# A change to a kernel

A Trainium2 kernel in Tile for eight cores. Each change is traced through the code before it is run; then its result is given, and at the end why.

## The inputs

From the reference program:

~~~python
D_MODEL = 1024
BATCH = 1
SEQ = 1024
DEPTH = 1
CHUNK = 64
D_MIX = D_MODEL
D_POOL = D_MIX // 2
POOL_WINDOWS = (2, 4, 8, 16)
N_POOL_GROUPS = len(POOL_WINDOWS)
POOL_GROUP = D_POOL // N_POOL_GROUPS
D_SGU = D_MIX - D_POOL
SGU_HEADS = 4
SGU_HEAD_DIM = D_SGU // SGU_HEADS
SGU_BLOCK = 128
D_IN = D_POOL + 2 * D_SGU
PEER_HEADS = 8
N_KEYS = 128
N_EXPERTS = N_KEYS * N_KEYS
PEER_TOPK = 16
D_QUERY = 256
D_HALF = D_QUERY // 2
PEER_TOKEN_BLOCK = 128
EPS = 1e-6
kernel_name = "hybrid_pool_sgu_peer_block"
_drawn_inputs = setup_float32
def setup_float32(seed: int = 0) -> dict:
    key = jax.random.key(0)
    ks = jax.random.split(key, 16)
    f32 = jnp.float32
    L, D = DEPTH, D_MODEL
    x = jax.random.normal(ks[0], (BATCH, SEQ, D), f32)
    norm1_g = 1.0 + 0.02 * jax.random.normal(ks[1], (L, D), f32)
    w_in = jax.random.normal(ks[2], (L, D, D_IN), f32) * D ** -0.5
    pool_w = jax.random.normal(ks[3], (L, N_POOL_GROUPS, POOL_GROUP, POOL_GROUP), f32) * POOL_GROUP ** -0.5
    pool_scale = 1.0 + 0.02 * jax.random.normal(ks[4], (L, D_POOL), f32)
    sgu_norm_g = 1.0 + 0.02 * jax.random.normal(ks[5], (L, D_SGU), f32)
    sgu_w = jax.random.normal(ks[6], (L, SGU_HEADS, SGU_BLOCK, SGU_BLOCK), f32) * SGU_BLOCK ** -0.5
    sgu_b = 1.0 + 0.02 * jax.random.normal(ks[7], (L, SGU_HEADS, SGU_BLOCK), f32)
    w_out = jax.random.normal(ks[8], (L, D_MIX, D), f32) * D_MIX ** -0.5
    norm2_g = 1.0 + 0.02 * jax.random.normal(ks[9], (L, D), f32)
    peer_wq = jax.random.normal(ks[10], (L, D, PEER_HEADS * D_QUERY), f32) * D ** -0.5
    peer_keys = jax.random.normal(ks[11], (L, 2, PEER_HEADS, N_KEYS, D_HALF), f32) * D_HALF ** -0.5
    peer_u = jax.random.normal(ks[12], (L, N_EXPERTS, D), f32) * D ** -0.5
    peer_v = jax.random.normal(ks[13], (L, N_EXPERTS, D), f32) * PEER_HEADS ** -0.5
    final_g = 1.0 + 0.02 * jax.random.normal(ks[14], (D,), f32)
    return {"x": x, "norm1_g": norm1_g, "w_in": w_in, "pool_w": pool_w,
            "pool_scale": pool_scale, "sgu_norm_g": sgu_norm_g, "sgu_w": sgu_w,
            "sgu_b": sgu_b, "w_out": w_out, "norm2_g": norm2_g, "peer_wq": peer_wq,
            "peer_keys": peer_keys, "peer_u": peer_u, "peer_v": peer_v,
            "final_g": final_g}
def setup_float32(seed=0):
    import zlib
    import numpy as np
    out = dict(_drawn_inputs(seed))
    spreads = {}
    factors = {'pool_scale': 11.663,
     'sgu_norm_g': 17.765,
     'sgu_b': 16.108,
     'norm2_g': 9.971,
     'final_g': 8.182}
    for name, (base, spread) in spreads.items():
        noise = np.random.default_rng([zlib.crc32(name.encode()), seed]).standard_normal(out[name].shape)
        drawn = base * np.exp(spread * noise) if base else spread * noise
        out[name] = __import__('jax').numpy.asarray(drawn.astype(out[name].dtype))
    for name, factor in factors.items():
        out[name] = (out[name] * factor).astype(out[name].dtype)
    return out
def setup_inputs():
    return {k: jnp.asarray(v).astype(jnp.bfloat16) for k, v in setup_float32(0).items()}
~~~

## The kernel

This version passes the check below. Parts that the changes do not touch are left out, as marked.

~~~python
# ... lines 1 to 3 stand in the diff
import concourse.tile as tile
from concourse import mybir
P = 128
ALL = [list(range(8))]
AF = mybir.ActivationFunctionType
OP = mybir.AluOpType
AX = mybir.AxisListType
F32 = mybir.dt.float32
BF = mybir.dt.bfloat16
I32 = mybir.dt.int32
NEG = -3.0e38
WINDOWS = (2, 4, 8, 16)
def input_shard_spec():
    c = ("core_a", "core_b", "hbm")
    return {"peer_wq": (None, None, c), "peer_keys": (None, None, c, None, None)}
def _bands():
    main = np.zeros((8, P, 4, P), np.float32)
    halo = np.zeros((8, 16, 4, P), np.float32)
    for c in range(8):
        for g, w in enumerate(WINDOWS):
            for t in range(P):
                pos = c * P + t
                n = min(pos + 1, w)
                for s in range(t - n + 1, t + 1):
                    if s >= 0:
                        main[c, s, g, t] += 1.0 / n
                    else:
                        halo[c, 16 + s, g, t] += 1.0 / n
                main[c, t, g, t] -= 1.0
    b = ml_dtypes.bfloat16
    return main.reshape(8, P, 512).astype(b), halo.reshape(8, 16, 512).astype(b)
def kernel(tc: tile.TileContext, ins: dict, outs: list) -> None:
    nc = tc.nc
    out = outs[0]
    b16 = ml_dtypes.bfloat16
    x = ins["x"][0]
    w_in, w_out, wq = ins["w_in"][0], ins["w_out"][0], ins["peer_wq"][0]
    u_tab, v_tab = ins["peer_u"][0], ins["peer_v"][0]
    band_np, halo_np = _bands()
    band_d = nc.inline_tensor(band_np, name="band_c")
    bhalo_d = nc.inline_tensor(halo_np, name="bhalo_c")
    ident_d = nc.inline_tensor(np.eye(P, dtype=np.float32).astype(b16), name="ident_c")
    iota_i_d = nc.inline_tensor(np.tile(np.arange(P, dtype=np.int32), (P, 1)), name="iotai_c")
    TB, GT = 16, 32
    NS = 32
    ND = P - NS
    iota_e_d = nc.inline_tensor(
        np.tile(np.repeat(np.arange(P, dtype=np.float32), TB), (P, 1)).astype(b16), name="iotae_c")
# ... lines 52 to 55 left out
                sel_np[r * 16 + a, s, s * 16 + a] = 1.0
    sel_d = nc.inline_tensor(sel_np.reshape(P, 8 * P).astype(b16), name="sel_c")
    pid = nc.sync.partition_id()
    with (
        tc.sbuf_pool(name="mem", bufs=1) as mem,
        tc.psum_pool(name="ps", bufs=2) as pp,
    ):
        sizes = {F32: 4, I32: 4, BF: 2}
        cursor = {"E1": 152 * 1024, "L1": 168 * 1024, "G": 190 * 1024}
        limit = {"E1": 190 * 1024, "L1": 184 * 1024, "G": 212832}
        def at(off, shape, dt, name):
            return mem.tile(shape, dt, name=name, offset=off)
        def in_(region, shape, dt, name):
            n = int(np.prod(shape[1:])) * sizes[dt]
            off = cursor[region]
            cursor[region] = off + (n + 31) // 32 * 32
            assert cursor[region] <= limit[region], (region, name)
            return mem.tile(shape, dt, name=name, offset=off)
        x_own = in_("E1", [P, 1024], BF, "x_own")
        x_halo = in_("E1", [16, 1024], BF, "x_halo")
        ident = in_("G", [P, P], BF, "ident")
        nc.sync.dma_start(out=ident[:], in_=ident_d[:, :])
        nc.sync.dma_start(out=x_own[:], in_=x[bass.ds(pid * P, P), :])
        nc.sync.dma_start(out=x_halo[:], in_=x[bass.ds((pid * P + 1008) % 1024, 16), :])
        vecs = in_("G", [24, P], BF, "vecs")
        nc.scalar.dma_start(out=vecs[0:8, :], in_=ins["norm1_g"][0].rearrange("(a b) -> a b", b=P))
        nc.scalar.dma_start(out=vecs[8:16, :], in_=ins["norm2_g"][0].rearrange("(a b) -> a b", b=P))
        nc.scalar.dma_start(out=vecs[16:20, :], in_=ins["pool_scale"][0].rearrange("(a b) -> a b", b=P))
        nc.scalar.dma_start(out=vecs[20:24, :], in_=ins["sgu_norm_g"][0].rearrange("(a b) -> a b", b=P))
        w_in_s = at(114688, [P, 8, 1536], BF, "w_in_s")
        for k in range(8):
            nc.sync.dma_start(out=w_in_s[:, k, :], in_=w_in[k * P:(k + 1) * P, :])
        band = in_("E1", [P, 512], BF, "band")
        bhalo = in_("E1", [16, 512], BF, "bhalo")
        nc.sync.dma_start(out=band[:], in_=band_d[bass.ds(pid, 1), :, :].rearrange("a p f -> (a p) f"))
        nc.sync.dma_start(out=bhalo[:], in_=bhalo_d[bass.ds(pid, 1), :, :].rearrange("a p f -> (a p) f"))
        pool_w = in_("E1", [P, 4, P], BF, "pool_w")
        nc.sync.dma_start(out=pool_w[:], in_=ins["pool_w"][0].rearrange("g c d -> c g d"))
        sgu_w = in_("E1", [P, 4, P], BF, "sgu_w")
        nc.sync.dma_start(out=sgu_w[:], in_=ins["sgu_w"][0].rearrange("h i j -> i h j"))
        sgu_b = in_("E1", [P, 512], BF, "sgu_b")
        nc.sync.dma_start(
            out=sgu_b[:], in_=ins["sgu_b"][0].rearrange("h i -> (h i)").unsqueeze(0).to_broadcast([P, 512]))
        w_out_s = at(139264, [P, 8, 1024], BF, "w_out_s")
        w_out_v = w_out.rearrange("(k p) n -> p k n", p=P)
        for k in range(0, 8, 2):
            nc.sync.dma_start(out=w_out_s[:, k:k + 2, :], in_=w_out_v[:, k:k + 2, :])
        xs = in_("E1", [P, 1024], BF, "xs")
        nc.sync.dma_start(out=xs[ND:P, :], in_=ins["norm2_g"][0].unsqueeze(0).to_broadcast([NS, 1024]))
        keys = in_("G", [P, 2, P], BF, "keys")
        nc.sync.dma_start(out=keys[:], in_=ins["peer_keys"][0, :, 0].rearrange("p k d -> k p d"))
        u_v = u_tab.rearrange("(c i p) d -> c p i d", c=8, p=P)[bass.ds(pid, 1)].rearrange("c p i d -> (c p) i d")
        u_h = [at(16384 * n, [P, 8, 1024], BF, f"u_s{n}") for n in range(2)]
        for i in range(0, 8, 2):
            nc.sync.dma_start(out=u_h[0][:, i:i + 2, :], in_=u_v[:, i:i + 2, :])
        iota_i = in_("G", [P, P], I32, "iota_i")
        mhalf = in_("G", [P, 1], F32, "mhalf")
        nc.gpsimd.memset(mhalf[:], -0.5)
        def rstd_of(ss, n, rows, nm, lo=0):
            ms = in_("G", [P, 1], F32, nm + "_ms")
            nc.vector.tensor_scalar(ms[lo:lo + rows, :], ss, 1.0 / n, 1e-6, OP.mult, OP.add)
            r = in_("G", [P, 1], F32, nm + "_r")
            nc.gpsimd.tensor_tensor(r[lo:lo + rows, :], ms[lo:lo + rows, :], mhalf[lo:lo + rows, :], OP.pow)
            return r[lo:lo + rows, :]
        warm = in_("E1", [P, 512], BF, "warm")
        nc.vector.memset(warm[:], 0.0)
        wg = in_("E1", [P, 1], F32, "wg")
        nc.scalar.activation(wg[:], warm[:, 0:1], AF.Gelu_apprx_tanh)
        for n in range(18):
            pw = pp.tile([P, 512], F32, name="pw", tag="g")
            nc.tensor.matmul(pw[:], warm[:, 0:P], warm[:], start=True, stop=True)
        pt = pp.tile([P, 1024], BF, name="pt", tag="tr")
        nc.tensor.transpose(pt[:, 0:24], vecs[:], ident[0:24, 0:24])
        vcol = in_("G", [P, 24], F32, "vcol")
        nc.vector.tensor_copy(vcol[:], pt[:, 0:24])
        g1, g2, psc, gsg = vcol[:, 0:8], vcol[:, 8:16], vcol[:, 16:20], vcol[:, 20:24]
        junk = in_("E1", [P, 1024], BF, "junk")
        ss1 = in_("E1", [P, 2], F32, "ss1")
        nc.scalar.activation(junk[:], x_own[:], AF.Square, accum_out=ss1[:, 0:1])
        nc.scalar.activation(junk[0:16, :], x_halo[:], AF.Square, accum_out=ss1[0:16, 1:2])
        r1 = rstd_of(ss1[:, 0:1], 1024.0, P, "n1")
        r1h = rstd_of(ss1[0:16, 1:2], 1024.0, 16, "n1h")
        xn = in_("E1", [P, 1024], BF, "xn")
        xnh = in_("E1", [16, 1024], BF, "xnh")
        nc.vector.tensor_scalar(xn[:], x_own[:], r1, None, OP.mult)
        nc.vector.tensor_scalar(xnh[:], x_halo[:], r1h, None, OP.mult)
        xnT = in_("E1", [P, 8, 144], BF, "xnT")
        pt = pp.tile([P, 1024], BF, name="pt", tag="tr")
        for k in range(8):
            nc.tensor.transpose(pt[:, k * P:(k + 1) * P], xn[:, k * P:(k + 1) * P], ident[:])
        for k in (0, 4):
            nc.vector.tensor_tensor(
                xnT[:, k:k + 4, 0:P], pt[:, k * P:(k + 4) * P].rearrange("p (k t) -> p k t", t=P),
                g1[:, k:k + 4].unsqueeze(2).to_broadcast([P, 4, P]), OP.mult)
        pt = pp.tile([P, 1024], BF, name="pt", tag="tr")
        for k in range(8):
            nc.tensor.transpose(pt[:, k * 16:(k + 1) * 16], xnh[:, k * P:(k + 1) * P], ident[0:16, 0:16])
        nc.vector.tensor_tensor(
            xnT[:, :, P:144], pt[:, 0:128].rearrange("p (k t) -> p k t", t=16),
            g1.unsqueeze(2).to_broadcast([P, 8, 16]), OP.mult)
        for n in range(6):
            pw = pp.tile([P, 512], F32, name="pw", tag="g")
            nc.tensor.matmul(pw[:], warm[:, 0:P], warm[:], start=True, stop=True)
        pa = pp.tile([P, 512], F32, name="pa", tag="a")
        pv = pp.tile([P, 512], F32, name="pv", tag="b")
        pu = pp.tile([P, 512], F32, name="pu", tag="a")
        ph = pp.tile([P, 512], F32, name="ph", tag="b")
        for k in range(8):
            st, sto = k == 0, k == 7
            nc.tensor.matmul(pv[:], xnT[:, k, 0:P], w_in_s[:, k, 1024:1536], start=st, stop=sto)
            nc.tensor.matmul(pa[:], xnT[:, k, 0:P], w_in_s[:, k, 0:512], start=st, stop=sto)
            nc.tensor.matmul(ph[0:16, :], xnT[:, k, P:144], w_in_s[:, k, 0:512], start=st, stop=sto)
        for n in range(4):
# ... lines 169 to 175 stand in the diff
        a_s = in_("E1", [P, 512], BF, "a_s")
        ah_s = in_("E1", [16, 512], BF, "ah_s")
        nc.vector.tensor_copy(a_s[:], pa[:])
        nc.vector.tensor_copy(ah_s[:], ph[0:16, :])
        uT = in_("E1", [P, 512], F32, "uT")
        nc.scalar.activation(uT[:], pu[:], AF.Gelu_apprx_tanh)
        abT = in_("E1", [P, 8, P], BF, "abT")
        pd = pp.tile([P, 512], F32, name="pd", tag="a")
        for g in range(4):
            sl = slice(g * P, (g + 1) * P)
            nc.tensor.matmul(pd[:, sl], a_s[:, sl], band[:, sl], start=True, stop=False)
            nc.tensor.matmul(pd[:, sl], ah_s[:, sl], bhalo[:, sl], start=False, stop=True)
        dT = in_("E1", [P, 512], BF, "dT")
        nc.scalar.copy(dT[:], pd[:])
        py = pp.tile([P, 512], F32, name="py", tag="b")
        for g in range(4):
            sl = slice(g * P, (g + 1) * P)
            nc.tensor.matmul(py[:, sl], pool_w[:, g, :], dT[:, sl], start=True, stop=True)
        nc.vector.tensor_tensor(
            abT[:, 0:4, :], py[:].rearrange("p (g t) -> p g t", t=P),
            psc.unsqueeze(2).to_broadcast([P, 4, P]), OP.mult)
        st6 = in_("E1", [P, 6], F32, "st6")
        mv = in_("E1", [P, 2], F32, "mv")
        nc.vector.bn_stats(st6[:], vg[:])
        nc.vector.bn_aggr(mv[:], st6[:])
        rv = rstd_of(mv[:, 1:2], 1.0, P, "nv")
        vn = in_("E1", [P, 512], BF, "vn")
        nc.vector.tensor_scalar(vn[:], vg[:], mv[:, 0:1], rv, OP.subtract, OP.mult)
        wsT = in_("E1", [P, 4, P], BF, "wsT")
        pt = pp.tile([P, 1024], BF, name="pt", tag="tr")
        for h in range(4):
            nc.tensor.transpose(pt[:, h * P:(h + 1) * P], sgu_w[:, h, :], ident[:])
        nc.vector.tensor_copy(wsT[:].rearrange("p h i -> p (h i)"), pt[:, 0:512])
        nc.vector.memset(wsT[64:128, :, 0:64], 0.0)
        pg = pp.tile([P, 512], F32, name="pg", tag="a")
        for h in range(4):
            sl = slice(h * P, (h + 1) * P)
            nc.tensor.matmul(pg[:, sl], vn[:, sl], wsT[:, h, :], start=True, stop=True)
        gt = in_("E1", [P, 512], F32, "gt")
        for h in range(4):
            sl = slice(h * P, (h + 1) * P)
            nc.vector.scalar_tensor_tensor(gt[:, sl], pg[:, sl], gsg[:, h:h + 1], sgu_b[:, sl], OP.mult, OP.add)
        nc.vector.tensor_tensor(abT[:, 4:8, :].rearrange("p h t -> p (h t)"), gt[:], uT[:], OP.mult)
        h_s = in_("G", [P, 1024], F32, "h_s")
        ss2 = in_("E1", [P, 2], F32, "ss2")
        ph0 = pp.tile([P, 512], F32, name="ph0", tag="a")
        ph1 = pp.tile([P, 512], F32, name="ph1", tag="b")
        for phn, n in ((ph0, 0), (ph1, 1)):
            for k in range(4):
                nc.tensor.matmul(phn[:], abT[:, k, :], w_out_s[:, k, n * 512:(n + 1) * 512], start=k == 0, stop=False)
        for phn, n in ((ph0, 0), (ph1, 1)):
            for k in range(4, 8):
                nc.tensor.matmul(phn[:], abT[:, k, :], w_out_s[:, k, n * 512:(n + 1) * 512], start=False, stop=k == 7)
        for n, phn in enumerate((ph0, ph1)):
            sl = slice(n * 512, (n + 1) * 512)
            nc.vector.tensor_tensor(h_s[:, sl], phn[:], x_own[:, sl], OP.add)
            nc.scalar.activation(junk[:, sl], h_s[:, sl], AF.Square, accum_out=ss2[:, n:n + 1])
        ss2t = in_("E1", [P, 1], F32, "ss2t")
        nc.vector.tensor_tensor(ss2t[:], ss2[:, 0:1], ss2[:, 1:2], OP.add)
        r2 = rstd_of(ss2t[:], 1024.0, P, "n2")
        xb = in_("E1", [P, 1024], BF, "xb")
        xbT = in_("G", [P, 8, P], BF, "xbT")
        pts = [pp.tile([P, 1024], BF, name="pt", tag="tr") for _ in range(2)]
        for n in range(2):
            sl = slice(n * 512, (n + 1) * 512)
            nc.vector.tensor_scalar(xb[:, sl], h_s[:, sl], r2, None, OP.mult)
            for k in range(4):
                nc.tensor.transpose(pts[n][:, k * P:(k + 1) * P], xb[:, (n * 4 + k) * P:(n * 4 + k + 1) * P], ident[:])
        nc.vector.tensor_tensor(
            xbT[:, 0:4, :], pts[0][:, 0:512].rearrange("p (k t) -> p k t", t=P),
            g2[:, 0:4].unsqueeze(2).to_broadcast([P, 4, P]), OP.mult)
        for k in range(4):
            nc.scalar.activation(xbT[:, 4 + k, :], pts[1][:, k * P:(k + 1) * P], AF.Copy, scale=g2[:, 4 + k:5 + k])
# ... lines 249 to 261 stand in the diff
        pt = pp.tile([P, 1024], BF, name="pt", tag="tr")
        for j in range(2):
            nc.tensor.transpose(pt[:, j * P:(j + 1) * P], keys[:, j, :], ident[:])
        nc.vector.tensor_copy(keysT[:].rearrange("p a b -> p (a b)"), pt[:, 0:256])
        uT_s = at(32 * 1024, [P, 8, 2048], BF, "uT_s")
        def u_transpose(i):
            pt = pp.tile([P, 1024], BF, name="pt", tag="tr")
            for k in range(8):
                nc.tensor.transpose(pt[:, k * P:(k + 1) * P], u_h[i // 8][:, i % 8, k * P:(k + 1) * P], ident[:])
            eng = nc.scalar.copy if i % 3 else nc.vector.tensor_copy
# ... lines 272 to 278 stand in the diff
                remote_sem=sems[0], repeat="R p f -> S p R f")
            cc.wait_inc(sems[0], inc, acquire=[xall[:]])
            def after_exchange(dst):
                nc.gpsimd.tensor_copy(dst, xall[0:1, 0:dst.shape[1], 0, 0:2])
            after_exchange(iota_i[0:1, 0:4].rearrange("p (a b) -> p a b", b=2).bitcast(BF)[:, :, 0:2])
            after_exchange(u_h[1][0:1, 0:8:2, 0:2])
            after_exchange(iota_e[0:1, 0:1, 0:2])
            after_exchange(v_s[0:1, 0:16:4, 0:2])
            after_exchange(sel[0:1, 0:1, 0:2])
            after_exchange(fg[0:1, 0:2].unsqueeze(1))
            nc.sync.dma_start(out=xs_d[:, :], in_=xs[ND:P, :])
            nc.sync.dma_start(out=iota_i[:], in_=iota_i_d[:, :])
            for i in range(0, 8, 2):
                nc.sync.dma_start(out=u_h[1][:, i:i + 2, :], in_=u_v[:, 8 + i:10 + i, :])
            nc.sync.dma_start(out=iota_e[:].rearrange("p a b -> p (a b)"), in_=iota_e_d[:, :])
            for i in range(0, 16, 4):
                nc.sync.dma_start(out=v_s[:, i:i + 4, :], in_=v_v[:, i:i + 4, :])
            nc.sync.dma_start(out=sel[:].rearrange("p a b -> p (a b)"), in_=sel_d[:, :])
            nc.sync.dma_start(out=fg[:], in_=ins["final_g"][:].unsqueeze(0).to_broadcast([P, 1024]))
            qT = at(152 * 1024, [P, 2, 1024], BF, "qT")
            for hf in range(2):
                for p in range(2):
                    pq = pp.tile([P, 512], F32, name="pq", tag="a" if p else "b")
                    for k in range(8):
                        nc.tensor.matmul(pq[:], wq_s[:, k, p * P:(p + 1) * P], xall[:, hf * 4:hf * 4 + 4, k, :],
                                         start=k == 0, stop=k == 7)
                    nc.scalar.copy(qT[:, p, hf * 512:(hf + 1) * 512], pq[:])
            sc = at(156 * 1024, [P, 16, P], F32, "sc")
            s2b = [in_("L1", [P, P], F32, f"s2_{n}") for n in range(2)]
            t16 = in_("L1", [P, 8, 2, 16], F32, "t16")
            for q4 in range(4):
                pq = pp.tile([P, 512], F32, name="pq", tag="a" if q4 % 2 else "b")
                for j in range(4):
                    hp = q4 * 4 + j
                    h, p = hp // 2, hp % 2
                    nc.tensor.matmul(pq[:, j * P:(j + 1) * P], qT[:, p, h * P:(h + 1) * P], keysT[:, p, :],
                                     start=True, stop=True)
                nc.vector.scalar_tensor_tensor(
                    sc[:, q4 * 4:(q4 + 1) * 4, :].bitcast(I32), pq[:].bitcast(I32).rearrange("p (a b) -> p a b", b=P),
                    -128, iota_i[:].unsqueeze(1).to_broadcast([P, 4, P]), OP.bitwise_and, OP.bitwise_or)
                for j in range(4):
                    hp = q4 * 4 + j
                    h, p = hp // 2, hp % 2
                    s2 = s2b[j % 2]
                    nc.vector.max(t16[:, h, p, 0:8], sc[:, hp, :])
                    nc.vector.match_replace(s2[:], t16[:, h, p, 0:8], sc[:, hp, :], NEG)
# ... lines 325 to 329 left out
            nc.vector.tensor_scalar(ii[:, :, 0, :], t16[:, :, 0, :].bitcast(I32), 127, 7,
                                    OP.bitwise_and, OP.logical_shift_left)
            nc.vector.tensor_scalar(ii[:, :, 1, :], t16[:, :, 1, :].bitcast(I32), 127, None, OP.bitwise_and)
            mx = in_("L1", [P, 8], F32, "mx")
            nc.vector.scalar_tensor_tensor(mx[:], t16[:, :, 0, 0], 1.0, t16[:, :, 1, 0], OP.add, OP.add)
            t1m = in_("L1", [P, 8, 16], F32, "t1m")
            nc.vector.tensor_tensor(t1m[:], t16[:, :, 0, :], mx[:].unsqueeze(2).to_broadcast([P, 8, 16]), OP.subtract)
            cv = at(164 * 1024, [P, 8, 54], F32, "cv")
            ci = at(164 * 1024 + 1792, [P, 8, 54], I32, "ci")
            off = 0
            for lo, hi, nb in ((0, 1, 16), (1, 2, 8), (2, 4, 5), (4, 8, 3), (8, 16, 1)):
                na = hi - lo
                for dst, s1, s2, op in ((cv, t1m[:, :, lo:hi], t16[:, :, 1, 0:nb], OP.add),
                                    (ci, ii[:, :, 0, lo:hi], ii[:, :, 1, 0:nb], OP.bitwise_or)):
                    nc.vector.tensor_tensor(
                        dst[:, :, off:off + na * nb].rearrange("p h (a b) -> p h a b", b=nb),
                        s1.unsqueeze(3).to_broadcast([P, 8, na, nb]),
                        s2.unsqueeze(2).to_broadcast([P, 8, na, nb]), op)
                off += na * nb
            key = in_("L1", [P, 8, 54], F32, "key")
            nc.vector.scalar_tensor_tensor(key[:].bitcast(I32), cv[:].bitcast(I32), -16384, ci[:],
                                           OP.bitwise_and, OP.bitwise_or)
            best = in_("L1", [P, 8, 16], F32, "best")
            for h in range(8):
                k2 = k2b[h % 2]
                nc.vector.max(best[:, h, 0:8], key[:, h, :])
                nc.vector.match_replace(k2[:], best[:, h, 0:8], key[:, h, :], NEG)
                nc.vector.max(best[:, h, 8:16], k2[:])
            eg = in_("L1", [P, 8, 16], F32, "eg")
            nc.scalar.activation(eg[:], best[:], AF.Exp, bias=1.0)
            zs = in_("L1", [P, 8], F32, "zs")
            nc.vector.tensor_reduce(zs[:], eg[:], AX.X, OP.add)
            nc.vector.reciprocal(zs[:], zs[:])
            lists = in_("L1", [P, 3, P], BF, "lists")
            nc.vector.tensor_tensor(lists[:, 2, :].rearrange("p (h k) -> p h k", k=16), eg[:],
                                    zs[:].unsqueeze(2).to_broadcast([P, 8, 16]), OP.mult)
            ij = in_("L1", [P, 2, P], I32, "ij")
            bb = best[:].rearrange("p h k -> p (h k)").bitcast(I32)
            nc.vector.tensor_scalar(ij[:, 0, :], bb, 7, 127, OP.logical_shift_right, OP.bitwise_and)
            nc.vector.tensor_scalar(ij[:, 1, :], bb, 127, None, OP.bitwise_and)
            nc.vector.tensor_copy(lists[:, 0:2, :], ij[:])
            pt = pp.tile([P, 1024], BF, name="pt", tag="tr")
            for j in range(3):
                nc.tensor.transpose(pt[:, j * P:(j + 1) * P], lists[:, j, :], ident[:])
            lTs = in_("L1", [P, 3, P], BF, "lTs")
            nc.vector.tensor_copy(lTs[:].rearrange("p a b -> p (a b)"), pt[:, 0:384])
            inc = cc.remote_dma_broadcast_einops(
# ... lines 377 to 453 stand in the diff
                    f0, f1 = f0[:, 0:512], f0[:, 512:1024]
                else:
                    f0 = pp.tile([P, 512], F32, name="f0", tag="g")
                    f1 = pp.tile([P, 512], F32, name="f1", tag="g")
                for e in range(2 if q < 3 else 0):
# ... lines 459 to 502 stand in the diff
~~~

## The check

Each version is built for the chip and then run in the instruction-level simulator with its race detector on. The run must end, and the outputs must be finite and agree with the reference within bounds. A version can fail by a data race, a semaphore race, a deadlock, NaN or inf, wrong values, a read of memory that it has not written, or a refusal by the build. The simulator fills memory that was never written with NaN and refuses most reads of bytes that still belong to an earlier tile. Tile gives a tile its slot at its first write; tiles of one tag take their slots in the order in which the code first writes them, while other ready work may be reordered; a deadlock over slots is found when the kernel is built. The race detector takes semaphore waits and drains, with what follows from them, as order. Queue order serves between TensorE's matmuls and transposes, except in the row-tile case below; on another engine it does not order a compute instruction's write after an earlier compute instruction's read, whatever the distance. It also counts as data races, when nothing orders them, two engines on one PSUM bank and 32-partition quadrant, reads included; two matmuls from different row tiles of one tiling mode into one bank and quadrant; and two Pool instructions in which different Q7 cores both read or both write the same 16 partitions, the cores being counted from each operand's start partition. A wait on an engine's compute instruction covers its earlier compute instructions. Most reads of SBUF or PSUM bytes last written under another tensor's name are refused, padding included.

## Change 1, to the kernel above

~~~diff
--- before.py
+++ after.py
@@ -1,3 +1,4 @@
+from contextlib import ExitStack
 import numpy as np
 import ml_dtypes
 import concourse.bass as bass
@@ -169,7 +170,7 @@
             for k in range(8):
                 nc.tensor.matmul(pu[:, n * P:(n + 1) * P], w_in_s[:, k, 512 + n * P:512 + (n + 1) * P],
                                  xnT[:, k, 0:P], start=k == 0, stop=k == 7)
-        wq_s = at(128 * 1024, [P, 8, 256], BF, "wq_s")
+        wq_s = at(96 * 1024, [P, 8, 256], BF, "wq_s")
         nc.sync.dma_start(out=wq_s[:], in_=wq.rearrange("(k p) n -> p k n", p=P))
         vg = in_("E1", [P, 512], F32, "vg")
         nc.scalar.activation(vg[:], pv[:], AF.Gelu_apprx_tanh)
@@ -249,13 +250,13 @@
         xs_d = tc.dram_tile([NS, 1024], BF, name="xs_d")
         nc.vector.tensor_tensor(xs[ND:P, :], xb[ND:P, :], xs[ND:P, :], OP.mult)
         xall = at(65536, [P, 8, 8, P], BF, "xall")
-        Gsb = [at((128 + 8 * c) * 1024, [P, 8, 16, GT], BF, f"Gs{c}") for c in range(2)]
-        Gr = [at((112 + 8 * c) * 1024, [P, 8, 16, GT], BF, f"Gr{c}") for c in range(2)]
+        Gsb = [at((96 + 8 * c) * 1024, [P, 8, 16, GT], BF, f"Gs{c}") for c in range(2)]
+        Gr = [at((80 + 8 * c) * 1024, [P, 8, 16, GT], BF, f"Gr{c}") for c in range(2)]
         fin = in_("L1", [P, 1024], BF, "fin")
         lT = in_("G", [P, 3, P], BF, "lT")
         sel = in_("G", [P, 8, P], BF, "sel")
         fg = in_("G", [P, 1024], BF, "fg")
-        v_s = at(81920, [P, 16, 1024], BF, "v_s")
+        v_s = at(112 * 1024, [P, 16, 1024], BF, "v_s")
         v_v = v_tab.rearrange("(c i p) d -> c p i d", c=8, p=P)[bass.ds(pid, 1)].rearrange("c p i d -> (c p) i d")
         iota_e = in_("L1", [P, P, TB], BF, "iota_e")
         keysT = in_("G", [P, 2, P], BF, "keysT")
@@ -272,7 +273,7 @@
             eng(uT_s[:, :, i * P:(i + 1) * P], pt[:].rearrange("p (k e) -> p k e", e=P))
         for i in range(8):
             u_transpose(i)
-        with tc.collective(replica_groups=ALL, shared_outs=[xall[:], lT[:]], sems=2) as cc:
+        with tc.collective(replica_groups=ALL, shared_outs=[xall[:], lT[:], Gr[0][:], Gr[1][:]], sems=4) as cc:
             sems = list(cc.sems)
             inc = cc.remote_dma_broadcast_einops(
                 xall[:].rearrange("p r k t -> p r (k t)"), xbT[:].rearrange("p k t -> p (k t)"),
@@ -377,77 +378,157 @@
                 lT[:].rearrange("p a t -> p (a t)"), lTs[:].rearrange("p a t -> p (a t)"),
                 remote_sem=sems[1], rearrange="R (S k) f -> S (R k) f")
             cc.wait_inc(sems[1], inc, acquire=[lT[:]])
-        with tc.collective(replica_groups=ALL, shared_outs=[Gr[0][:], Gr[1][:]], sems=2) as cc:
-            sems = list(cc.sems)
-            def gates(c):
-                G = Gsb[c % 2] if c < 2 else at((128 + 8 * (c % 2)) * 1024, [P, 8, 16, GT], BF, f"Gs{c}")
-                for o in range(0, GT, TB):
-                    A = at(152 * 1024, [P, P, TB], BF, f"A{c}_{o}")
-                    B = at(156 * 1024, [P, P, TB], BF, f"B{c}_{o}")
-                    def bc(j):
-                        return lT[:, j, c * GT + o:c * GT + o + TB].unsqueeze(1).to_broadcast([P, P, TB])
-                    nc.vector.tensor_tensor(A[:], iota_e[:], bc(0), OP.is_equal)
-                    nc.vector.tensor_tensor(A[:], A[:], bc(2), OP.mult)
-                    nc.vector.tensor_tensor(B[:], iota_e[:], bc(1), OP.is_equal)
-                    for t4 in range(0, TB, 4):
-                        pgm = pp.tile([P, 4, P], F32, name="pgm", tag="g")
-                        for t in range(4):
-                            nc.tensor.matmul(pgm[:, t, :], B[:, :, t4 + t], A[:, :, t4 + t], start=True, stop=True)
-                        nc.scalar.copy(
-                            G[:].rearrange("p s i t -> p (s i) t")[:, :, o + t4:o + t4 + 4],
-                            pgm[:].rearrange("p t f -> p f t"))
-                return G
-            def send_gates(cc, sem, c, G):
+            act_h = [at(16384 * n, [P, 8, 8, ND], BF, f"act{n}") for n in range(2)]
+            def u_block(b):
+                i, hf = b // 2, b % 2
+                pz = pp.tile([P, 512], F32, name="pz", tag="a" if hf else "b")
+                for k in range(8):
+                    nc.tensor.matmul(pz[:, 0:4 * ND], uT_s[:, k, i * P:(i + 1) * P],
+                                     xall[:, hf * 4:hf * 4 + 4, k, 0:ND], start=k == 0, stop=k == 7)
+                nc.scalar.activation(act_h[i // 8][:, i % 8, hf * 4:hf * 4 + 4, :],
+                                     pz[:, 0:4 * ND].rearrange("p (r t) -> p r t", t=ND), AF.Gelu_apprx_tanh)
+            for b in range(16):
+                u_block(b)
+            stack = ExitStack()
+            stack.enter_context(tc.manual_schedule())
+            AB, Gs = {}, {}
+            def gate_hots(g):
+                base = 144 if g in (1, 3) else 152
+                A = at(base * 1024, [P, P, TB], BF, f"A{g}")
+                B = at((base + 4) * 1024, [P, P, TB], BF, f"B{g}")
+                def bc(j):
+                    return lT[:, j, g * TB:(g + 1) * TB].unsqueeze(1).to_broadcast([P, P, TB])
+                nc.vector.tensor_tensor(A[:], iota_e[:], bc(0), OP.is_equal)
+                nc.vector.tensor_tensor(A[:], A[:], bc(2), OP.mult)
+                nc.vector.tensor_tensor(B[:], iota_e[:], bc(1), OP.is_equal)
+                AB[g] = (A, B)
+            def gate_sums(g):
+                A, B = AB[g]
+                c, o = g // 2, g % 2 * TB
+                if o == 0:
+                    Gs[c] = Gsb[c] if c < 2 else at(96 * 1024, [P, 8, 16, GT], BF, "Gs2")
+                for t4 in range(0, TB, 4):
+                    pgm = pp.tile([P, 4, P], F32, name="pgm", tag="g")
+                    for t in range(4):
+                        nc.tensor.matmul(pgm[:, t, :], B[:, :, t4 + t], A[:, :, t4 + t], start=True, stop=True)
+                    nc.scalar.copy(
+                        Gs[c][:].rearrange("p s i t -> p (s i) t")[:, :, o + t4:o + t4 + 4],
+                        pgm[:].rearrange("p t f -> p f t"))
+            def send_gates(cc, sem, c):
                 inc = cc.remote_dma_broadcast_einops(
-                    Gr[c][:].rearrange("p r i t -> p r (i t)"), G[:].rearrange("p s i t -> p s (i t)"),
+                    Gr[c][:].rearrange("p r i t -> p r (i t)"), Gs[c][:].rearrange("p s i t -> p s (i t)"),
                     remote_sem=sem, rearrange="R p S f -> S p R f")
                 cc.wait_inc(sem, inc, acquire=[Gr[c][:]])
-            send_gates(cc, sems[0], 0, gates(0))
             idx = in_("G", [P, NS], I32, "idx")
-            nc.vector.scalar_tensor_tensor(idx[:], lT[:, 0, ND:P], 128.0, lT[:, 1, ND:P], OP.mult, OP.add)
             dots = in_("G", [P, NS], F32, "dots")
+            act_s = in_("G", [P, NS], F32, "act_s")
             coef = in_("G", [P, NS], BF, "coef")
             ysp = pp.tile([P, 8, 64], F32, name="ysp", tag="tr")
-            slots = [12 * 1024, 14 * 1024, 28 * 1024, 30 * 1024] + [(160 + 2 * n) * 1024 for n in range(4)]
-            for t in range(NS):
-                xr = at(slots[t % 2], [P, 1024], BF, f"xr{t}")
-                ug = at(slots[2 + t % 3], [P, 1024], BF, f"ug{t}")
-                vg_ = at(slots[5 + t % 3], [P, 1024], BF, f"vg{t}")
-                nc.sync.dma_start(out=xr[:], in_=xs_d[t:t + 1, :].to_broadcast([P, 1024]))
-                nc.gpsimd.indirect_dma_start(ug[:], None, u_tab, bass.IndirectOffsetOnAxis(idx[:, t:t + 1], 0))
-                nc.gpsimd.indirect_dma_start(vg_[:], None, v_tab, bass.IndirectOffsetOnAxis(idx[:, t:t + 1], 0))
-                nc.vector.scalar_tensor_tensor(ug[:], ug[:], 1.0, xr[:], OP.mult, OP.mult, accum_out=dots[:, t:t + 1])
-                nc.scalar.activation(dots[:, t:t + 1], dots[:, t:t + 1], AF.Gelu_apprx_tanh)
-                nc.vector.tensor_tensor(coef[:, t:t + 1], dots[:, t:t + 1], lT[:, 2, ND + t:ND + t + 1], OP.mult)
-                for k in range(8):
-                    nc.tensor.matmul(ysp[:, k, t:t + 1], vg_[:, k * P:(k + 1) * P], coef[:, t:t + 1],
-                                     start=True, stop=True)
-            send_gates(cc, sems[1], 1, gates(1))
-            act_h = [at(16384 * n, [P, 8, 8, ND], BF, f"act{n}") for n in range(2)]
-            for i in range(16):
-                for hf in range(2):
-                    pz = pp.tile([P, 512], F32, name="pz", tag="a" if hf else "b")
+            free = {"x": [160, 162], "u": [12, 14, 184, 186], "v": [28, 30, 164, 166, 188]}
+            XR, UG, VR = {}, {}, {}
+            def row(kind, t, held):
+                off = free[kind].pop(0)
+                held[t] = (at(off * 1024, [P, 1024], BF, f"{kind}r{t}"), off)
+                return held[t][0]
+            def by_shuffle(t):
+                return t >= 14 or t % 2 == 1
+            def fetch():
+                while len(XR) < NS and free["x"]:
+                    t = len(XR)
+                    xr = row("x", t, XR)
+                    if by_shuffle(t):
+                        nc.sync.dma_start(out=xr[:].rearrange("(q r) d -> q r d", r=32)[:, 0, :],
+                                          in_=xs_d[t:t + 1, :].to_broadcast([4, 1024]))
+                    else:
+                        nc.sync.dma_start(out=xr[:], in_=xs_d[t:t + 1, :].to_broadcast([P, 1024]))
+                while True:
+                    t = min(len(UG), len(VR))
+                    if t >= NS:
+                        break
+                    if len(UG) <= len(VR) and free["u"]:
+                        t = len(UG)
+                        nc.gpsimd.indirect_dma_start(row("u", t, UG)[:], None, u_tab,
+                                                     bass.IndirectOffsetOnAxis(idx[:, t:t + 1], 0))
+                    elif len(VR) < len(UG) and free["v"]:
+                        t = len(VR)
+                        nc.gpsimd.indirect_dma_start(row("v", t, VR)[:], None, v_tab,
+                                                     bass.IndirectOffsetOnAxis(idx[:, t:t + 1], 0))
+                    else:
+                        break
+            gone = set()
+            def release(kind, held, t):
+                if held[t][1] not in gone:
+                    free[kind].append(held[t][1])
+            def tick(t):
+                if t < NS:
+                    (xr, _), (ug, _) = XR[t], UG[t]
+                    if by_shuffle(t):
+                        nc.vector.stream_shuffle(xr[:].bitcast(F32), xr[:].bitcast(F32), [0] * 32)
+                    if t < 14 and t % 2 == 0:
+                        nc.vector.scalar_tensor_tensor(ug[:], ug[:], 1.0, xr[:], OP.mult, OP.mult,
+                                                       accum_out=dots[:, t:t + 1])
+                    else:
+                        nc.vector.tensor_tensor(ug[:], ug[:], xr[:], OP.mult)
+                        nc.scalar.activation(ug[:], ug[:], AF.Copy, accum_out=dots[:, t:t + 1])
+                    release("x", XR, t)
+                    release("u", UG, t)
+                if 0 <= t - 1 < NS:
+                    e = slice(t - 1, t)
+                    nc.scalar.activation(act_s[:, e], dots[:, e], AF.Gelu_apprx_tanh)
+                    nc.vector.tensor_tensor(coef[:, e], act_s[:, e], lT[:, 2, ND + t - 1:ND + t], OP.mult)
+                if 0 <= t - 2 < NS:
+                    vr = VR[t - 2][0]
                     for k in range(8):
-                        nc.tensor.matmul(pz[:, 0:4 * ND], uT_s[:, k, i * P:(i + 1) * P], xall[:, hf * 4:hf * 4 + 4, k, 0:ND],
-                                         start=k == 0, stop=k == 7)
-                    nc.scalar.activation(act_h[i // 8][:, i % 8, hf * 4:hf * 4 + 4, :],
-                                         pz[:, 0:4 * ND].rearrange("p (r t) -> p r t", t=ND), AF.Gelu_apprx_tanh)
-            late = gates(2)
-        Gr += [at((32 + 8 * c) * 1024, [P, 8, 16, GT], BF, f"Gr{c + 2}") for c in range(1)]
+                        nc.tensor.matmul(ysp[:, k, t - 2:t - 1], vr[:, k * P:(k + 1) * P], coef[:, t - 2:t - 1],
+                                         start=True, stop=True)
+                    release("v", VR, t - 2)
+                fetch()
+            nc.vector.scalar_tensor_tensor(idx[:], lT[:, 0, ND:P], 128.0, lT[:, 1, ND:P], OP.mult, OP.add)
+            fetch()
+            W = {}
+            def weigh(s, n):
+                if n == 0:
+                    W[s] = at((144 + 4 * (s % 2)) * 1024, [P, 16, 8, 16], BF, f"W{s}")
+                c, o = s * 16 // GT, s * 16 % GT
+                isl = slice(n * 8, (n + 1) * 8)
+                nc.vector.tensor_tensor(
+                    W[s][:, isl], act_h[n][:, :, :, s * 16:(s + 1) * 16],
+                    Gr[c][:, :, isl, o:o + 16].rearrange("p r i t -> p i r t"), OP.mult)
+            u_plan = {0: [lambda: gate_hots(0)], 1: [lambda: gate_hots(1)], 2: [lambda: gate_sums(0)],
+                      4: [lambda: gate_sums(1), lambda: send_gates(cc, sems[2], 0), lambda: gate_hots(2)],
+                      6: [lambda: gate_sums(2), lambda: gate_hots(3)],
+                      8: [lambda: gate_sums(3), lambda: send_gates(cc, sems[3], 1)],
+                      14: [lambda: weigh(0, 0)]}
+            u_ticks = {3: 1, 4: 1, 5: 1, 6: 1, 7: 1, 8: 1, 9: 1, 10: 1, 11: 1, 12: 1, 13: 2, 14: 1, 15: 1}
+            nt = 0
+            for b in range(16):
+                for f in u_plan.get(b, []):
+                    f()
+                if b == 12:
+                    gone |= {184, 186, 188}
+                for _ in range(u_ticks.get(b, 0)):
+                    tick(nt)
+                    nt += 1
+                u_block(16 + b)
+            free["x"] += [40, 42]
+            free["u"] += [44]
+            free["v"] += [46, 60, 62]
+            weigh(0, 1)
+        Gr += [at(32 * 1024, [P, 8, 16, GT], BF, "Gr2")]
         Yr = [at((48 + 2 * s) * 1024, [P, 1024], BF, f"Yr{s}") for s in range(6)]
         fall = at(64 * 1024, [P, 8, 1024], BF, "fall")
         with tc.collective(
                 replica_groups=ALL, sems=11,
                 shared_outs=[fall[:], Gr[2][:]] + [y[:] for y in Yr]) as cc:
             sems = list(cc.sems)
-            send_gates(cc, sems[0], 2, late)
+            fetch()
             def finish_quarter(q):
                 lo = q * 32
                 rows = slice(lo, lo + 32)
                 if q == 3:
                     yT = at(160 * 1024, [P, 8, P], BF, "yT")
-                    nc.gpsimd.memset(yT[:], 0.0)
-                    nc.scalar.copy(yT[:, :, ND:P], ysp[:, :, 0:NS])
+                    nc.vector.memset(yT[:], 0.0)
+                    nc.vector.tensor_copy(yT[:, :, ND:P], ysp[:, :, 0:NS])
                     f0 = pp.tile([P, 1024], BF, name="pt", tag="tr")
                     for k in range(8):
                         nc.tensor.transpose(f0[:, k * P:(k + 1) * P], yT[:, k, :], ident[:])
@@ -459,44 +540,69 @@
                     for n, fn in enumerate((f0, f1)):
                         nc.tensor.matmul(fn[:], sel[:, 2 * q + e, :], Yr[2 * q + e][:, n * 512:(n + 1) * 512],
                                          start=e == 0, stop=e == 1)
+                yield
                 fs = in_("G", [P, 2], F32, f"fs{q}")
-                fj = at((184) * 1024, [P, 1024], BF, f"fj{q}")
+                fj = at(184 * 1024, [P, 1024], BF, f"fj{q}")
                 for n, fn in enumerate((f0, f1)):
                     sl = slice(n * 512, (n + 1) * 512)
                     nc.vector.tensor_tensor(h_s[rows, sl], fn[rows, :], h_s[rows, sl], OP.add)
                     nc.scalar.activation(fj[rows, sl], h_s[rows, sl], AF.Square, accum_out=fs[rows, n:n + 1])
+                yield
                 ft = in_("G", [P, 1], F32, f"ft{q}")
                 nc.vector.tensor_tensor(ft[rows, :], fs[rows, 0:1], fs[rows, 1:2], OP.add)
                 r3 = rstd_of(ft[rows, :], 1024.0, 32, f"nf{q}", lo=lo)
+                yield
                 nc.vector.scalar_tensor_tensor(fin[rows, :], h_s[rows, :], r3, fg[rows, :], OP.mult, OP.mult)
                 inc = cc.remote_dma_broadcast_einops(
                     fall[rows, :, :], fin[rows, :], remote_sem=sems[7 + q], repeat="R p f -> S p R f")
                 cc.wait_inc(sems[7 + q], inc, acquire=[fall[rows, :, :]])
+                yield
                 nc.sync.dma_start(
                     out=out[0].rearrange("(r p) d -> p r d", r=8)[rows, :, :], in_=fall[rows, :, :])
-            for s in range(6):
-                W = at((144 + 4 * (s % 2)) * 1024, [P, 16, 8, 16], BF, f"W{s}")
-                Ys = at((186 + 2 * (s % 2)) * 1024, [P, 1024], BF, f"Ys{s}")
-                c, o = s * 16 // GT, s * 16 % GT
-                for n in range(2):
-                    isl = slice(n * 8, (n + 1) * 8)
-                    nc.vector.tensor_tensor(
-                        W[:, isl], act_h[n][:, :, :, s * 16:(s + 1) * 16],
-                        Gr[c][:, :, isl, o:o + 16].rearrange("p r i t -> p i r t"), OP.mult)
-                y0 = pp.tile([P, 512], F32, name="y0", tag="a")
-                y1 = pp.tile([P, 512], F32, name="y1", tag="b")
-                for i in range(16):
-                    nc.tensor.matmul(y0[:], W[:, i].rearrange("p r t -> p (r t)"), v_s[:, i, 0:512],
-                                     start=i == 0, stop=i == 15)
-                    nc.tensor.matmul(y1[:], W[:, i].rearrange("p r t -> p (r t)"), v_s[:, i, 512:1024],
-                                     start=i == 0, stop=i == 15)
-                nc.scalar.copy(Ys[:, 0:512], y0[:])
-                nc.vector.tensor_copy(Ys[:, 512:1024], y1[:])
-                inc = cc.remote_dma_broadcast_einops(
-                    Yr[s][:], Ys[:], remote_sem=sems[1 + s], rearrange="R (S a) d -> S (R a) d")
-                cc.wait_inc(sems[1 + s], inc, acquire=[Yr[s][:]])
-                if s in (2, 4):
-                    finish_quarter(s // 2 - 1)
-                if s == 5:
-                    finish_quarter(3)
-                    finish_quarter(2)
+            fin_at = {10: 0, 18: 1, 21: 3}
+            running = []
+            Y = {}
+            for vb in range(24):
+                s, qd = vb // 4, vb % 4
+                if vb in (1, 4):
+                    gate_hots(4 if vb == 1 else 5)
+                if vb in (3, 6):
+                    gate_sums(4 if vb == 3 else 5)
+                if vb == 6:
+                    send_gates(cc, sems[0], 2)
+                if qd == 1 and s < 5:
+                    weigh(s + 1, 0)
+                    weigh(s + 1, 1)
+                if nt < NS + 2:
+                    tick(nt)
+                    nt += 1
+                for gen in list(running):
+                    if next(gen, 0) == 0:
+                        running.remove(gen)
+                if vb in fin_at:
+                    gen = finish_quarter(fin_at[vb])
+                    next(gen)
+                    running.append(gen)
+                if qd == 0:
+                    Y[s] = (pp.tile([P, 512], F32, name="y0", tag="a"), pp.tile([P, 512], F32, name="y1", tag="b"))
+                y0, y1 = Y[s]
+                for i in range(qd * 4, qd * 4 + 4):
+                    for n, yn in enumerate((y0, y1)):
+                        nc.tensor.matmul(yn[:], W[s][:, i].rearrange("p r t -> p (r t)"),
+                                         v_s[:, i, n * 512:(n + 1) * 512], start=i == 0, stop=i == 15)
+                if qd == 3:
+                    Ys = at((186 + 2 * (s % 2)) * 1024, [P, 1024], BF, f"Ys{s}")
+                    nc.scalar.copy(Ys[:, 0:512], y0[:])
+                    (nc.vector.tensor_copy if s == 5 else nc.scalar.copy)(Ys[:, 512:1024], y1[:])
+                    inc = cc.remote_dma_broadcast_einops(
+                        Yr[s][:], Ys[:], remote_sem=sems[1 + s], rearrange="R (S a) d -> S (R a) d")
+                    cc.wait_inc(sems[1 + s], inc, acquire=[Yr[s][:]])
+            while nt < NS + 2:
+                tick(nt)
+                nt += 1
+            running.append(finish_quarter(2))
+            while running:
+                for gen in list(running):
+                    if next(gen, 0) == 0:
+                        running.remove(gen)
+            stack.close()
~~~

### Trace

1. Hunks in order.
 - An `ExitStack` import.
 - `wq_s` moves from 128 KiB to 96 KiB. `Gsb` moves to 96 and 104, `Gr` to 80 and 88, `v_s` to 112 (up to 144).
 - The first collective takes `Gr[0]`, `Gr[1]` and four semaphores; the middle collective goes.
 - The first 16 `u_block` calls run early. A `manual_schedule` is then entered, and gates, row ticks and dense blocks are interleaved by hand.
 - Rows come from `free` lists, and some `xr` rows are spread with `stream_shuffle`.
 - `finish_quarter` becomes a generator, and its `yT` work moves to the Vector engine.
 - The last loop becomes 24 `vb` steps over `W`, `Y`, `Ys`, `Yr`.

2. Address map in KiB. `act0` is 8·8·96·2 = 12288 bytes, so it takes 0–12, and `act1` takes 16–28. `uT_s` is 32–64, `xall` 64–80, `Gr` 80–96, `Gsb` 96–112, `v_s` 112–144, and `W` or A1/B1/A3/B3 144–152. The other A/B tiles take 152–160 and the x rows 160–164. `wq_s` (96–100) overlaps `Gs0`, which is first written in `gate_sums(0)`, after the `pq` matmuls that read `wq_s`. `v_s` overlaps `w_in_s` (112–136) and `w_out_s` (136–152); their last readers are the `pu` and `phn` matmuls, earlier in code. No printed tile sits at 80–96 before `Gr`.

3. Does a remote write reach live bytes in the second collective? `Gr2` takes 32–40, `Yr` 48–60, `fall` 64–80. The last readers of `uT_s` and `xall` are in `u_block(31)`, before the `with`. The rows added afterwards are 40, 42, 44, 46, 60 and 62, which are disjoint from all three.

4. Can a row still hold 184, 186 or 188 when `fj` or `Ys` needs it? The first `fetch` gives U0..U3 at 12, 14, 184, 186 and V0..V3 at 28, 30, 164, 166. Tick 0 gives U4@12, V4@188. Tick 6 gives V9@188, U10@184; tick 7 gives V10@28, U11@186; tick 9 gives V12@164, U13@14. `gone` is set at b=12, before tick 9. Tick 10 drops 184; tick 11 drops 186 (U11) and 188 (V9). `Ys0` is written at vb=3 and `fj0` at vb=11. No row is held there by then.

5. Do the ticks run dry? `u_ticks` sums to 14, so ticks 0–13 run beside the dense blocks. Tick 12 fetches U14@12, V14@28; tick 13 fetches U15@14, V15@30. The `fetch()` inside the new collective adds X16@40, X17@42, U16@44, V16@46. From tick 14 each step releases one U slot and fetches U(t+3). Ticks 14–33 fall on vb 0–19, so `ysp` is complete before `finish_quarter(3)` at vb=21. `yT` at 160 comes after the last x row (t=31, vb=17).

6. A/B and W. `gate_hots(2)` at b=4 reuses 152 after `gate_sums(0)` at b=2. `gate_hots(3)` at b=6 reuses 144 after `gate_sums(1)` at b=4. `weigh(0, 0)` at b=14 follows `gate_sums(3)` at b=8. `gate_hots(5)` at vb=4 follows `gate_sums(4)` at vb=3. `weigh(2)` at vb=5 reuses W0, last read at vb=3. `Gs2` at 96 is written at vb=3, after the send of `Gs0` at b=4. Every reuse points backwards in code, which leaves no slot cycle.

7. Waits. Before use, `Gr0` is acquired at b=4, `Gr1` at b=8 (first read by `weigh(2)` at vb=5), and `Gr2` at vb=6 (first read by `weigh(4)` at vb=13). `Yr0` and `Yr1` are waited for at vb=3 and 7, and `finish_quarter(0)` starts at vb=10. Semaphores used: 0–3 in the first collective; 0, 1–6 and 7–10 in the second, eleven in all. None is used twice.

8. PSUM. Tag `tr` has two slots: `ysp` holds one, and `f0` of quarter 3 takes the other. Tag `g` serves `pgm` until vb=6, then `f0`/`f1`. `pz` and `y0`/`y1` share `a` and `b`, each read out before its slot returns. The `yT` copy is VectorE reading PSUM and writing SBUF, which is legal. Four fp32 tags of 2 KiB with two slots fill the eight banks.

9. New space in G is `act_s`, 128 bytes. The printed G tiles sum to about 14400 of 18272 bytes, so growth that small needs no further count.

10. The `xr` rows. For odd t, and for all t from 14, the DMA is `out=xr[:].rearrange("(q r) d -> q r d", r=32)[:, 0, :]`. It writes partitions 0, 32, 64 and 96 only. The next access is `nc.vector.stream_shuffle(xr[:].bitcast(F32), xr[:].bitcast(F32), [0] * 32)`, whose input operand names all 128 partitions. Who wrote the other 124 under the name `xr1`? The printed lines show no memset and no second DMA into it.

11. Follow t=1. XR1 is at 162 KiB, `[P, 1024]` bf16, 162–164. The earlier tile there is `sc` (156 + 8 = 164), written on all partitions by `scalar_tensor_tensor`. So partitions 1–31, 33–63, 65–95 and 97–127 still carry bytes last written as `sc`. The mask of zeros sends only partition 0 of each quadrant to the outputs, so the values in `xr` would come out right if nothing objected. The Trainium skill's VectorE page describes the shuffle as a 32-way permute ahead of the crossbar: lanes are streamed in and then routed, so the mask does not narrow what the operand reads.

12. Could even t have initialised the slot under the same name? Even t before 14 use 160, and each row is its own tile `xr{t}`. A full write as `xr0` does not cover `xr1`. The same gap recurs at 162 for t=3, 5 and on, and at 40 and 42 for t=16 and 17, where `uT_s` bytes lie. The access is unconditional and no schedule avoids it.

13. Neighbours of the shuffle: input and output coincide within each quadrant, and `tensor_tensor(ug, ug, xr)` depends on it. The fp32 view moves bf16 pairs, which stay finite for finite data. No numeric fault is visible there.

14. Ranking. Addresses, row rotation, semaphores and PSUM slots close. The certain exposure is the first `stream_shuffle`, at tick 1, reading 124 partitions of `xr1` that still belong to `sc`. It would escape only if the simulator counted just the masked source partitions as read. The forecast is a refused read at that instruction, before any output is written.

Verdict before the run: it reads memory that it has not written, or goes out of bounds (chance of passing: 36 in 100).

### Result

The version read memory that it had not written, or went out of bounds.

~~~text
concourse.bass_interp.WorkerFailure: Worker process crashed during simulation: 1 (exit code 1), 2 (exit code 1), 3 (exit code 1), 4 (exit code 1), 5 (exit code 1), 6 (exit code 1), 7 (exit code 1), 8 (exit code 1)
Worker 1 raised RuntimeError: Attempt to read data for sbuf tensor xr1_971 (id: 95) accessed memory that's potentially conflicting with
- sc_576 (line 68, id: 70)
(The other workers' errors are in this exception's `raised`, and on stderr.)
~~~

## Trying a fix

Steps 10 to 12 found this fault. In worker 1's message `xr1_971` (id 95) is the row tile of t=1, and `sc_576` (line 68, id 70) is the earlier owner at 162 KiB. Each x slot needs one lasting tile, written whole at first, also for t=16 and t=17.

~~~diff
--- before.py
+++ after.py
@@ -426,5 +426,5 @@
             ysp = pp.tile([P, 8, 64], F32, name="ysp", tag="tr")
             free = {"x": [160, 162], "u": [12, 14, 184, 186], "v": [28, 30, 164, 166, 188]}
-            XR, UG, VR = {}, {}, {}
+            XR, UG, VR, XT = {}, {}, {}, {}
             def row(kind, t, held):
                 off = free[kind].pop(0)
@@ -436,6 +436,11 @@
                 while len(XR) < NS and free["x"]:
                     t = len(XR)
-                    xr = row("x", t, XR)
-                    if by_shuffle(t):
+                    off = free["x"].pop(0)
+                    fresh = off not in XT
+                    if fresh:
+                        XT[off] = at(off * 1024, [P, 1024], BF, f"xr_{off}")
+                    xr = XT[off]
+                    XR[t] = (xr, off)
+                    if by_shuffle(t) and not fresh:
                         nc.sync.dma_start(out=xr[:].rearrange("(q r) d -> q r d", r=32)[:, 0, :],
                                           in_=xs_d[t:t + 1, :].to_broadcast([4, 1024]))
~~~

Four lasting tiles at 160, 162, 40 and 42 KiB start with a full broadcast, so each later shuffle reads only bytes written under its own name. Stale lanes hold finite earlier rows and are overwritten. No space or instruction is added. Reuse now rests on access dependencies within a tile, which the four-partition DMA and the shuffle both carry. The main risk is a race or wrong value in the rescheduled rows or collectives that the early crash hid. Chance of passing: 77 in 100.

The patched version passed the check.

The patched version passed, which bears out the cause under the check; it was not run on a chip. The patch cures the fault that the check refuses. The later narrow rows still leave 124 partitions stale when the shuffle reads them, but those bytes were written under the same tile's name. It gives up the four-partition load for t=1, 16 and 17, which now take full broadcasts; the other 22 shuffled rows keep it. The race or wrong value named as the main risk did not show. A memset of the new tiles at 162, 40 and 42 before their first narrow DMA would be another place to mend; it was not tried.

## Why change 1 failed

The deciding rule is the check's: most reads of bytes last written under another tensor's name are refused, this `stream_shuffle`'s among them, and it goes by the partitions that the input operand names, not by those that the mask keeps. Before the change `nc.sync.dma_start(out=xr[:], in_=xs_d[t:t + 1, :].to_broadcast([P, 1024]))` filled every row tile on all partitions. On a chip the mask likely discards the stale lanes, so that only the checker objects.

The trace in hindsight. The forecast was right. Steps 10 and 11 decided it, and the message settles step 14's doubt whether only masked source lanes count as read.

Step 12's "Even t before 14 use 160" holds: x0 takes 160 and x1 162, x2 the freed 160 and x3 the freed 162, and so on by turns. Its "at 40 and 42 for t=16 and 17" is right too, and with one lasting tile per slot those were the two further slots to fill. The step leaves out the even rows at 160 from t=14: `xr14` there is also loaded on four partitions, and its other 124 still carry the bytes of `xr12`. Step 9's sum of the printed G tiles recounts to 14400; left-out lines could add to it.

Step 7's "are waited for at vb=3 and 7" is false as worded: `cc.wait_inc` executes nothing there. It only declares the count, and the later reads of `Yr0` and `Yr1` wait for it. The step's "is acquired at b=4" and its like for `Gr1` and `Gr2` are to be read the same way. Step 8's "Four fp32 tags" is loose: the `pt` tiles of tag `tr` are bf16, though their 1024 elements fill the same 2 KiB.

The failing run stopped at tick 1, so beyond the build, which found no deadlock over slots, it says little about the clean closings of steps 2 to 8. The patched version keeps their addresses, plan and semaphores, and it passed.

To carry over. When a write to a tile is narrowed, as by a DMA to a few partitions that a `stream_shuffle` is to spread, compare the bytes written under that tile's name with all that each later input operand names, whatever a mask discards.
